# A change to a kernel

A Trainium2 kernel in Tile for eight cores. Each change is traced through the code before it is run; then its result is given, and at the end why.

## The inputs

From the reference program:

~~~python
D_MODEL = 1024
BATCH = 1
SEQ = 256
DEPTH = 1
HEAD_DIM = 64
N_HEADS_MOBA = 8
N_HEADS_RWKV = 8
W_MOBA = N_HEADS_MOBA * HEAD_DIM
W_RWKV = N_HEADS_RWKV * HEAD_DIM
MOBA_BLOCK = 256
MOBA_TOPK = 3
Q_CHUNK = 32
NUM_BUCKETS = 32
MAX_DISTANCE = 1024
D_FF = 2816
DECAY_LORA = 64
AAA_LORA = 64
GATE_LORA = 160
RMS_EPS = 1e-6
GN_EPS = HEAD_DIM * 1e-5
IN_COLS = 3 * W_MOBA + 3 * W_RWKV + 2 * D_MODEL
kernel_name = "hybrid_moba_rwkv7_macaron"
_drawn_inputs = setup_float32
def setup_float32(seed: int = 0) -> dict:
    key = jax.random.key(0)
    ks = iter(jax.random.split(key, 48))
    L, D = DEPTH, D_MODEL
    nrm = lambda shape, s: s * jax.random.normal(next(ks), shape, jnp.float32)
    uni = lambda shape, lo, hi: jax.random.uniform(next(ks), shape, jnp.float32, lo, hi)
    return {
        "x": jax.random.normal(next(ks), (BATCH, SEQ, D), jnp.float32),
        "rel_bias": nrm((NUM_BUCKETS, N_HEADS_MOBA), 0.1),
        "norm_ffn1": 1.0 + nrm((L, D), 0.05),
        "ffn1_gate": _dense(next(ks), (L, D, D_FF), D),
        "ffn1_up": _dense(next(ks), (L, D, D_FF), D),
        "ffn1_down": _dense(next(ks), (L, D_FF, D), D_FF),
        "norm_mix": 1.0 + nrm((L, D), 0.05),
        "w_in": _dense(next(ks), (L, D, IN_COLS), D),
        "mix_rkv": uni((L, 3, W_RWKV), 0.0, 1.0),
        "mix_wag": uni((L, 3, D), 0.0, 1.0),
        "w_lora_a": _dense(next(ks), (L, D, DECAY_LORA), D),
        "w_lora_b": _dense(next(ks), (L, DECAY_LORA, W_RWKV), DECAY_LORA, 0.1),
        "w0": uni((L, W_RWKV), -6.5, -1.5),
        "a_lora_a": _dense(next(ks), (L, D, AAA_LORA), D),
        "a_lora_b": _dense(next(ks), (L, AAA_LORA, W_RWKV), AAA_LORA, 0.1),
        "a0": nrm((L, W_RWKV), 0.1),
        "g_lora_a": _dense(next(ks), (L, D, GATE_LORA), D),
        "g_lora_b": _dense(next(ks), (L, GATE_LORA, W_RWKV), GATE_LORA),
        "k_k": 0.85 + nrm((L, W_RWKV), 0.05),
        "k_a": 1.0 + nrm((L, W_RWKV), 0.05),
        "r_k": nrm((L, N_HEADS_RWKV, HEAD_DIM), 0.1),
        "ln_x_w": 1.0 + nrm((L, W_RWKV), 0.05),
        "ln_x_b": nrm((L, W_RWKV), 0.02),
        "proj_a": _dense(next(ks), (L, W_MOBA, D), W_MOBA),
        "proj_b": _dense(next(ks), (L, W_RWKV, D), W_RWKV),
        "w_out": _dense(next(ks), (L, D, D), D),
        "norm_ffn2": 1.0 + nrm((L, D), 0.05),
        "ffn2_gate": _dense(next(ks), (L, D, D_FF), D),
        "ffn2_up": _dense(next(ks), (L, D, D_FF), D),
        "ffn2_down": _dense(next(ks), (L, D_FF, D), D_FF),
        "norm_final": 1.0 + nrm((D,), 0.05),
    }
def setup_float32(seed=0):
    import zlib
    import numpy as np
    out = dict(_drawn_inputs(seed))
    spreads = {}
    factors = {'rel_bias': 6.669,
     'w_lora_a': 8.0,
     'w_lora_b': 8.0,
     'a_lora_a': 4.762,
     'a_lora_b': 4.783,
     'a0': 4.563,
     'k_k': 5.559,
     'k_a': 3.994,
     'ln_x_w': 4.118,
     'ln_x_b': 8.0,
     'norm_ffn2': 2.935}
    for name, (base, spread) in spreads.items():
        noise = np.random.default_rng([zlib.crc32(name.encode()), seed]).standard_normal(out[name].shape)
        drawn = base * np.exp(spread * noise) if base else spread * noise
        out[name] = __import__('jax').numpy.asarray(drawn.astype(out[name].dtype))
    for name, factor in factors.items():
        out[name] = (out[name] * factor).astype(out[name].dtype)
    return out
def setup_inputs():
    return {k: jnp.asarray(v).astype(jnp.bfloat16) for k, v in setup_float32(0).items()}
~~~

## The kernel

This version passes the check below. Parts that the changes do not touch are left out, as marked.

~~~python
import math
import numpy as np
import ml_dtypes
import concourse.bass as bass
import concourse.tile as tile
from concourse import mybir
C8 = ("core_a", "core_b", "hbm")
def input_shard_spec():
    return {
        "rel_bias": (None, C8),
        "ffn1_gate": (None, None, C8),
        "ffn1_up": (None, None, C8),
        "ffn1_down": (None, None, C8),
        "ffn2_gate": (None, None, C8),
        "ffn2_up": (None, None, C8),
        "ffn2_down": (None, None, C8),
        "mix_rkv": (None, None, C8),
        "w_lora_a": (None, C8, None),
        "a_lora_a": (None, C8, None),
        "w_lora_b": (None, None, C8),
        "a_lora_b": (None, None, C8),
        "g_lora_b": (None, None, C8),
# ... lines 23 to 36 left out
BF = mybir.dt.bfloat16
F32 = mybir.dt.float32
OP = mybir.AluOpType
ACTF = mybir.ActivationFunctionType
KAP = 0.5 * math.exp(-0.5)
NEG = -1e30
def _bucket(d):
    if d < 16:
        return d
    starts = [16, 21, 27, 35, 46, 59, 77, 99, 128, 166, 216]
    b = 15
    for s in starts:
        if d >= s:
            b += 1
    return b
def _consts():
# ... lines 53 to 57 left out
    def add(name, m):
        nonlocal off
        full = np.zeros((128, m.shape[1]), np.float32)
        full[: m.shape[0]] = m
        cols[name] = (off, m.shape[1])
        off += m.shape[1]
        mats.append(full)
    add("eye", eye)
    add("two", 2.0 * eye)
    bd = eye.copy()
    bd[:64, :64] -= 1.0 / 64
    bd = bd[:, :64].copy()
    bd2 = np.zeros((128, 128), np.float32)
    bd2[:64, :64] = bd[:64]
# ... lines 72 to 75 left out
    blk[64:, 64:] = 1.0 / 64
    add("mean64", blk)
    bc = np.zeros((128, 2), np.float32)
    bc[:64, 0] = 1.0
# ... lines 80 to 94 left out
def kernel(tc, ins, outs):
    nc = tc.nc
    V, A, PE, SP, PL = nc.vector, nc.scalar, nc.tensor, nc.sync, nc.gpsimd
# ... lines 98 to 100 left out
    NC = carr.shape[1]
    CE = 256
    CM = cc_["lm4"][0]
    Wd = ins
    with tc.sbuf_pool(name="sb", bufs=1) as pool, tc.psum_pool(name="ps", bufs=1) as pp, \
            tc.tile_pool(name="dr", bufs=1, space=bass.MemoryType.DRAM) as dp, tc.manual_schedule():
        def sb(name, shape, dt=BF):
            return pool.tile(shape, dt, name=name)
        def ps(tag, name, shape, dt=F32):
            return pp.tile(shape, dt, tag=f"b{tag}", name=name)
        def mm(out, l, r, start, stop):
            PE.matmul(out, lhsT=l, rhs=r, start=start, stop=stop, skip_group_check=True)
        def lnexp():
            A.preload_act_table_set("natural_log_exp_and_others")
        MS = [(0, 128), (128, 128), (256, 96)]
        rA = [sb(f"rA{m}", [w, 8, 256]) for m, (o, w) in enumerate(MS)]
        rB = [sb(f"rB{m}", [w, 8, 256]) for m, (o, w) in enumerate(MS)]
        recv2t = sb("recv2", [128, 8, 288])
        recv2 = recv2t[:, :, 32:288]
        recg = sb("recg", [128, 8, 64])
        lwa = sb("lwa", [128, 8, 128])
# ... lines 122 to 128 left out
        HV = [slice(0, 128), slice(128, 256)]
        slots = {}
        for h in range(2):
            for m in range(3):
                slots["A", h, m] = rA[m][:, :, HV[h]]
                slots["B", h, m] = rB[m][:, :, HV[h]]
            slots["2", h] = recv2[:, :, HV[h]]
            slots["4", h] = recv4[:, :, HV[h]]
            slots["5", h] = recv5[:, :, HV[h]]
# ... lines 138 to 146 left out
        A.dma_start(out=cst[:, 0:CE], in_=cdram[:, 0:CE])
        SP.dma_start(out=row1[:], in_=Wd["norm_ffn1"][0, :].rearrange("(f p) -> f p", p=128))
        SP.dma_start(out=xt[:, 1, :], in_=Wd["x"][0, 128:256, :])
        lnexp()
        def cn(name, rows=128):
            o, w = cc_[name]
            return cst[0:rows, o:o + w]
# ... lines 154 to 159 left out
        def hcols(m):
            return bass.DynSlice(m, 128, step=2) if m < 2 else slice(256, 352)
        def load_down(tag, d, gate=None):
            v = d[0, :, :].rearrange("(r c) f -> c r f", r=8)
            t01 = sb(f"d{tag}01", [128, 8, 256])
            t2 = sb(f"d{tag}2", [96, 8, 128])
            if gate is not None:
                for t in (t01, t2):
                    V.tensor_copy(t[0:1, 0, 0:1], gate)
            SP.dma_start(out=t01[:], in_=d[0, :, :].rearrange("(r c) f -> r c f", r=8)[:, 0:256, :].rearrange("r (j m) f -> j r (m f)", m=2))
            SP.dma_start(out=t2[:], in_=v[256:352, :, :])
            return [t01[:, :, 0:128], t01[:, :, 128:256], t2[:]]
# ... lines 172 to 210 left out
        lb = sb("lb", [128, 64])
        w6 = sb("w6", [128, 8, 384])
        lgb1 = sb("lgb1", [128, 64])
        lgb2 = sb("lgb2", [32, 64])
# ... lines 215 to 221 left out
        def load_w6(i):
            SP.dma_start(out=w6[:, :, 64 * i:64 * i + 64], in_=win[:, :, bass.ds(pid * 64 + W6OFF[i], 64)])
        incs = {}
        def gather(key, src):
            incs[key] = cc.remote_dma_broadcast_einops(slots[key], src, remote_sem=cc.sems[names.index(key)], repeat="R p f -> S p R f")
        def wait(key):
            cc.wait_inc(cc.sems[names.index(key)], incs[key], acquire=[slots[key]])
        wcount = [0]
        def warm(bank, dep, n):
            wcount[0] += 1
            pw_ = ps(bank, f"warm{wcount[0]}", [128, 256])
            for _ in range(n):
                mm(pw_[0:128, :], dep[:, 0:128], dep, True, True)
        warm(3, zer[:], 8)
        psv = ps(2, "psv", [128, 16], BF)
        PE.transpose(psv[:, 0:8], row1[:], cn("eye")[0:8, 0:8])
        V1 = sb("V1", [128, 8], F32)
        junk = sb("junk", [128, 1024])
# ... lines 240 to 250 left out
        for i in range(2):
            for f4 in range(2):
                pt = ps(4 + 2 * i + f4, f"pt{i}{f4}", [128, 4, 128])
                for j in range(4):
                    f = 4 * f4 + j
                    PE.matmul(pt[:, j, :], lhsT=xt[:, i, 128 * f:128 * f + 128], rhs=cn("eye"), start=True, stop=True)
                if i == 1 and f4 == 1:
                    for t in range(2):
                        V.tensor_scalar(dg[:, t, :], cn("eye"), rs1[:, t:t + 1], None, OP.mult)
                V.tensor_tensor(hT[:, 4 * f4:4 * f4 + 4, 128 * i:128 * i + 128], pt[:], V1[:, 4 * f4:4 * f4 + 4].unsqueeze(2).to_broadcast([128, 4, 128]), OP.mult)
        rn1 = sb("rn1", [128, 256], F32)
        def ffn_bank(tag, h, m):
            return ps(3 * h + m, f"gu{tag}{h}{m}", [128, 2, 128])
        def ffn_mm(p, h, m, j, src, wgt, ks=range(8)):
            o, w = MS[m]
            for k in ks:
                mm(p[0:w, j, :], wgt[:, k, hcols(m)], src[:, k, HV[h]], j == 0 and k == 0, k == 7)
        def ffn_us(tag, h, m, p, rstd):
            o, w = MS[m]
            us = sb(f"us{tag}{h}{m}", [128, 2, 128])
            sv = sb(f"sv{tag}{h}{m}", [128, 128])
            V.tensor_tensor(us[0:w, :, :], p[0:w, :, :], rstd[0:w, HV[h]].unsqueeze(1).to_broadcast([w, 2, 128]), OP.mult)
            A.activation(sv[0:w, :], us[0:w, 0, :], ACTF.Silu)
            return tag, h, m, us, sv
        def ffn_hd(t):
            tag, h, m, us, sv = t
            o, w = MS[m]
            hd = sb(f"hid{tag}{h}{m}", [w, 128])
            V.tensor_tensor(hd[:], us[0:w, 1, :], sv[0:w, :], OP.mult)
            gather((tag, h, m), hd[:])
            return hd
        def down(tag, h, rr, dw, pd, start):
            for m in range(3):
                wait((tag, h, m))
                for r in range(8):
                    mm(pd[:], dw[m][:, r, :], rr[m][:, r, HV[h]], start and m == 0 and r == 0, m == 2 and r == 7)
        gu = {}
        for h in range(2):
            for m in range(3):
                gu[h, m] = ffn_bank("A", h, m)
        for ks in (range(4), range(4, 8)):
            for m in range(3):
                ffn_mm(gu[0, m], 0, m, 0, hT, g1w, ks)
        prx = ps(6, "prx", [128, 256])
        for i in range(2):
            PE.matmul(prx[:, 128 * i:128 * i + 128], lhsT=onesb[:], rhs=dg[:, i, :], start=True, stop=True)
        V.tensor_copy(rn1[:], prx[:])
        for m in range(2):
            ffn_mm(gu[1, m], 1, m, 0, hT, g1w)
        us = {}
        for m in range(2):
            ffn_mm(gu[0, m], 0, m, 1, hT, u1w, range(4))
        def up(h, m):
            ffn_mm(gu[h, m], h, m, 1, hT, u1w, range(4, 8) if h == 0 and m < 2 else range(8))
            us[h, m] = ffn_us("A", h, m, gu[h, m], rn1)
        up(0, 0)
        up(0, 1)
        ffn_hd(us[0, 0])
        up(0, 2)
        ffn_hd(us[0, 1])
        up(1, 0)
        ffn_hd(us[0, 2])
        up(1, 1)
        ffn_hd(us[1, 0])
        ffn_hd(us[1, 1])
        pv2 = ps(0, "pv2", [128, 32], BF)
        ffn_mm(gu[1, 2], 1, 2, 0, hT, g1w)
        up(1, 2)
        hd = ffn_hd(us[1, 2])
        PE.transpose(pv2[:, 0:27], rows[:], cn("eye")[0:27, 0:27])
        gather("L", lws[:])
        lnexp()
        VB = sb("VB", [128, 27], F32)
        V.tensor_copy(VB[:], pv2[:, 0:27])
        pss = ps(1, "pss", [128, 16])
        for h in range(2):
            PE.matmul(pss[64 * h:64 * h + 64, 0:10], lhsT=srow[:], rhs=cn("eye")[0:10, 0:10], start=True, stop=True)
        VS = sb("VS", [128, 16], F32)
        V.tensor_copy(VS[:, 0:10], pss[:, 0:10])
        rbw = sb("rbw", [33, 128])
        V.tensor_copy(rbw[:], rb[:].to_broadcast([33, 128]))
        px = [ps(6 + h, f"px1{h}", [128, 128]) for h in range(2)]
        for h in range(2):
            mm(px[h][:], xt[:, h, bass.ds(ppid * 128, 128)], cn("two"), True, False)
        pv = ps(2, "pv", [128, 384])
        m1b = sb("m1b", [128, 24])
        m2b = sb("m2b", [128, 24])
        m1 = sb("m1", [128, 24], F32)
        V.tensor_scalar(m1[:], VB[:, 3:27], -1.0, 1.0, OP.mult, OP.add)
        V.tensor_copy(m2b[:], VB[:, 3:27])
        V.tensor_copy(m1b[:], m1[:])
        lw2 = sb("lw2", [128, 8, 128])
        def fold_wa(eng, dst, mv, a, k0=0, k1=8):
            eng.tensor_tensor(dst[:, k0:k1, 64 * a:64 * a + 64], lwa[:, k0:k1, 64 * a:64 * a + 64], mv[:, 8 * a + k0:8 * a + k1].unsqueeze(2).to_broadcast([128, k1 - k0, 64]), OP.mult)
        VH = sb("VH", [128, 3], F32)
        V.tensor_scalar(VH[:, 2:3], VB[:, 1:2], 0.5, None, OP.mult)
        V.tensor_scalar(VS[:, 10:13], VS[:, 7:10], -1.0, 1.0, OP.mult, OP.add)
        V.tensor_scalar(VS[:, 13:14], VS[:, 3:4], 0.5, None, OP.mult)
        V.tensor_scalar(VS[:, 14:15], VS[:, 3:4], -0.5, 1.0, OP.mult, OP.add)
        V.tensor_scalar(VH[:, 0:2], VS[:, 0:2], 0.5, None, OP.mult)
        rk_b = sb("rk_b", [128, 64])
        V.tensor_copy(rk_b[:], VS[:, 6:7].to_broadcast([128, 64]))
        V.memset(recv2t[:, :, 0:32], 0.0)
        V.memset(rmt[:, 0:32], 0.0)
        V.memset(tgx[:], 0.0)
        gvec = sb("gvec", [128, 384])
        gdr = dp.tile([128, 384], BF, name="gdr")
        x1f = sb("x1f", [128, 256])
        x1g = sb("x1g", [128, 256])
        x1q = sb("x1q", [128, 256])
        x1fg = sb("x1fg", [128, 256], F32)
        def partial(sq, bank, key):
            pq = ps(bank, f"pq{key}", [128, 2])
            for j in range(2):
                PE.matmul(pq[:, j:j + 1], lhsT=sq[:, 128 * j:128 * j + 128], rhs=onecol[:], start=True, stop=True)
            sp_ = sb(f"sp{key}", [128, 2])
            V.tensor_copy(sp_[:], pq[:])
            gather(key, sp_[:])
        down("A", 0, rA, d1w, px[0], False)
        V.tensor_scalar(x1g[:, HV[0]], px[0][:], 0.5, VB[:, 0:1], OP.mult, OP.mult)
        gather(("2", 0), x1g[:, HV[0]])
        A.activation(x1q[:, HV[0]], px[0][:], ACTF.Square, scale=0.5)
        down("A", 1, rA, d1w, px[1], False)
        V.tensor_scalar(x1g[:, HV[1]], px[1][:], 0.5, VB[:, 0:1], OP.mult, OP.mult)
        gather(("2", 1), x1g[:, HV[1]])
        A.activation(x1q[:, HV[1]], px[1][:], ACTF.Square, scale=0.5)
        wait("L")
        V.tensor_copy(w6[0:1, 0, :].rearrange("p (s c) -> p s c", c=64)[:, :, 0], x1g[0:1, 128:134])
        fold_wa(V, lw2, m2b, 0, 0, 4)
        partial(x1q, 5, "s2")
        V.tensor_copy(cst[0:1, CE:CE + 1], x1g[0:1, 0:1])
        fold_wa(V, lw2, m2b, 0, 4, 8)
        fold_wa(V, lw2, m2b, 1)
        PE.matmul(pv[:], lhsT=rbw[:], rhs=ohs[:], start=True, stop=True)
        for h in range(2):
            A.activation(x1f[:, HV[h]], px[h][:], ACTF.Copy, scale=0.5)
        A.dma_start(out=lb[0:64, :], in_=Wd["w_lora_b"][0, :, :])
        A.dma_start(out=lb[64:128, :], in_=Wd["a_lora_b"][0, :, :])
        A.copy(gvec[:], pv[:])
        load_w6(0)
        load_w6(1)
        for i in (2, 3, 4):
            load_w6(i)
        SP.dma_start(out=cst[:, CE:CM], in_=cdram[:, CE:CM])
        load_w6(5)
        lpid = PL.partition_id()
        wait(("2", 0))
        HS = [slice(0, 64), slice(64, 128)]
        CS = [slice(0, 128), slice(128, 256)]
        def mm8(out, w, src, start=True, stop=True, ks=range(8)):
            for k in ks:
                mm(out, w[:, k, :], src[:, k, :], start and k == 0, stop and k == 7)
        pwa = [ps(0, "pwa0", [128, 256]), ps(1, "pwa1", [128, 256])]
        def pwa_mm(h, i):
            w_ = (lwa, lw2)[i]
            for k in range(8):
                mm(pwa[i][:, HV[h]], w_[:, k, :], recv2[:, k, HV[h]], h == 0 and k == 0, h == 1 and k == 7)
        def rstd_bc(tag, s_, bank):
            l_ = sb(f"ls{tag}", [128, 2], F32)
            r_ = sb(f"rc{tag}", [128, 2], F32)
            A.activation(l_[:], s_[:], ACTF.Ln, scale=1.0 / 1024, bias=eps[:, 0:1])
            A.activation(r_[:], l_[:], ACTF.Exp, scale=-0.5)
            dd = sb(f"dd{tag}", [128, 2, 128])
            pr = ps(bank, f"pr{tag}", [128, 256])
            for j in range(2):
                V.tensor_scalar(dd[:, j, :], cn("eye"), r_[:, j:j + 1], None, OP.mult)
                PE.matmul(pr[:, 128 * j:128 * j + 128], lhsT=onesb[:], rhs=dd[:, j, :], start=True, stop=True)
            return pr, r_
# ... lines 419 to 426 left out
        G = sb("G", [128, 256])
# ... lines 428 to 445 left out
        V.memset(rmc[0:64, 0:1], 1.0)
        A.copy(rm, prm[:])
        A.copy(rmc[64:128, :], prm[64:128, 127:256])
        A.copy(rmc[0:64, 1:129], prm[0:64, 0:128])
        A.preload_act_table_set("exp_and_others")
        def split_start(bank, name, n):
            p = ps(bank, name, [128, n, 129])
            mm(p[:, :, 0], zer[:, 0:128], zer[:, 0:n], True, False)
            return p
        def split_proj(p, i, c0, src):
            for k in range(8):
                mm(p[0:64, i, 1:129], w6[:, k, c0:c0 + 64], src[:, k, 0:128], False, k == 7)
                mm(p[64:128, i, 0:129], w6[:, k, c0:c0 + 64], src[:, k, 127:256], False, k == 7)
        pk = split_start(2, "pk", 1)
        split_proj(pk, 0, 0, recv2)
        prv = split_start(3, "prv", 2)
        split_proj(prv, 0, 64, recv2)
        pka = ps(4, "pka", [128, 256])
        kav = sb("kav", [128, 256])
        pq_ = ps(2, "pqa", [64, 256])
        qa = sb("qa", [64, 256])
        wa1 = sb("wa1", [128, 256])
        wa2 = sb("wa2", [128, 257])
        V.memset(wa2[:, 0:1], 0.0)
        cx = sb("cx", [128, 129], F32)
        V.memset(cx[:, 0:1], -128.0)
        V.tensor_tensor(wa1[:], pwa[0][:], rm[:], OP.mult)
        V.tensor_tensor(wa2[:, 1:257], pwa[1][:], rm[:], OP.mult)
        V.tensor_tensor(wa1[:], wa1[:], wa2[:, 1:257], OP.subtract)
        hwa = sb("hwa", [128, 256])
        V.tensor_tensor(hwa[:], wa1[:], wa2[:, 0:256], OP.add)
        A.activation(hwa[0:64, :], hwa[0:64, :], ACTF.Tanh)
        pzw = ps(5, "pzw", [128, 128])
        pza = ps(7, "pza", [128, 128])
        for c in range(2):
            PE.matmul(pza[64 * c:64 * c + 64, :], lhsT=lb[64:128, :], rhs=hwa[64:128, 128 * c:128 * c + 128], start=True, stop=True)
        for c in range(2):
            PE.matmul(pzw[64 * c:64 * c + 64, :], lhsT=lb[0:64, :], rhs=hwa[0:64, 128 * c:128 * c + 128], start=True, stop=True)
        split_proj(prv, 1, 128, recv2)
        tk = sb("tk", [128, 129])
        uk = sb("uk", [128, 129])
        kmix = sb("kmix", [128, 128])
        thw = sb("thw", [128, 128], F32)
        tha = sb("tha", [128, 128])
        V.tensor_tensor(tk[:], pk[:, 0, :], rmc[:], OP.mult)
        trv = sb("trv", [128, 2, 129])
        V.tensor_scalar(uk[:], tk[:], VS[:, 8:9], None, OP.mult)
        A.activation(thw[:], pzw[:], ACTF.Tanh, scale=0.5, bias=VH[:, 0:1])
        A.activation(tha[:], pza[:], ACTF.Tanh, scale=0.5, bias=VH[:, 1:2])
        V.scalar_tensor_tensor(kmix[:], tk[:, 1:129], VS[:, 11:12], uk[:, 0:128], OP.mult, OP.add)
        kkr = sb("kkr", [128, 128])
        V.tensor_scalar(kkr[:], kmix[:], VS[:, 2:3], None, OP.mult)
        V.tensor_tensor_scan(cx[:, 1:129], thw[:], ones[:], -128.0, OP.add, OP.add)
        E = sb("E", [128, 129])
        Ef = sb("Ef", [128, 1], F32)
        Ei = sb("Ei", [128, 128])
        kk2 = sb("kk2", [128, 128])
        A.activation(kk2[:], kkr[:], ACTF.Square)
        A.activation(E[:], cx[:], ACTF.Exp, scale=-KAP)
        A.activation(Ei[:], cx[:, 1:129], ACTF.Exp, scale=KAP)
        pn = ps(0, "pn", [128, 2])
        PE.matmul(pn[:], lhsT=kk2[:], rhs=cn("bcol"), start=True, stop=True)
        mm8(pka[:], w6[:, :, 192:320], recv2, ks=range(0, 3))
        nmx = sb("nmx", [128, 2], F32)
        nn = sb("nn", [128, 2], F32)
        aa = sb("aa", [128, 128])
        V.tensor_scalar(aa[:], tha[:], 0.5, 0.5, OP.mult, OP.add)
        kka = sb("kka", [128, 128])
        V.tensor_tensor(kka[:], kkr[:], aa[:], OP.mult)
        ar = sb("ar", [128, 2, 128])
        V.scalar_tensor_tensor(ar[:, 0, :], kkr[:], -1.0, E[:, 0:128], OP.mult, OP.mult)
        bt = sb("bt", [128, 128])
        V.tensor_scalar(nmx[:], pn[:], 1e-24, None, OP.max)
        V.tensor_tensor(bt[:], kka[:], Ei[:], OP.mult)
        V.reciprocal(nn[:], nmx[:])
        V.tensor_tensor(trv[:], prv[:], rmc[:].unsqueeze(1).to_broadcast([128, 2, 129]), OP.mult)
        hm = sb("hm", [128, 8, 33])
        xg = sb("xg", [128, 8, 32])
        own = bass.ds(lpid * 32 + 31, 33)
        PL.tensor_tensor(hm[:], recv2t[:, :, own], rmt[:, own].unsqueeze(1).to_broadcast([128, 8, 33]), OP.mult)
        PL.tensor_tensor(xg[:], hm[:, :, 0:32], hm[:, :, 1:33], OP.subtract)
        PL.tensor_tensor(xg[:], xg[:], m2b[:, 16:24].unsqueeze(2).to_broadcast([128, 8, 32]), OP.mult)
        PL.tensor_tensor(xg[:], xg[:], hm[:, :, 1:33], OP.add)
        f1 = sb("f1", [128, 128])
        kp = sb("kp", [128, 128])
        kt = sb("kt", [128, 128])
        PL.tensor_scalar(f1[:], tha[:], VS[:, 13:14], VS[:, 14:15], OP.mult, OP.add)
        PL.tensor_tensor(kp[:], kmix[:], f1[:], OP.mult)
        PL.tensor_tensor(kt[:], kp[:], Ei[:], OP.mult)
        Bm = [sb(f"Bm{c}", [128, 256]) for c in range(2)]
        T = [sb(f"T{c}", [128, 2, 128]) for c in range(2)]
        Xs = [sb(f"Xs{c}", [128, 128]) for c in range(2)]
        tm = [sb(f"tm{c}", [128, 128]) for c in range(2)]
        pbs = [ps(6 + c, f"pb{c}", [128, 128]) for c in range(2)]
        for c in range(2):
            PE.matmul(pbs[c][:], lhsT=bt[HS[c], :], rhs=ar[HS[c], 0, :], start=True, stop=True)
        mm8(pka[:], w6[:, :, 192:320], recv2, ks=range(3, 8))
        pTs = [ps(c, f"pT{c}", [128, 2, 128]) for c in range(2)]
        for c in range(2):
            for j in range(2):
                mm(pTs[c][:, j, :], cn("eye"), cn("eye"), j == 0, False)
        urv = sb("urv", [128, 2, 129])
        rce = sb("rce", [128, 2], F32)
        A.activation(urv[:, 0, :], trv[:, 0, :], ACTF.Copy, scale=VS[:, 7:8])
        for c in range(2):
            V.scalar_tensor_tensor(tm[c][:], pbs[c][:], nn[:, c:c + 1], cn("um1"), OP.mult, OP.mult)
        for c in range(2):
            V.scalar_tensor_tensor(Bm[c][:, 0:128], pbs[c][:], nn[:, c:c + 1], cn("us"), OP.mult, OP.mult)
        for c in range(2):
            mm(pTs[c][:, 0, :], tm[c][:], cn("eye"), False, True)
            mm(pTs[c][:, 1, :], cn("eye"), tm[c][:], False, True)
            A.copy(T[c][:], pTs[c][:])
        A.activation(urv[:, 1, :], trv[:, 1, :], ACTF.Copy, scale=VS[:, 9:10])
        A.copy(kav[64:128, :], pka[64:128, :])
        mm8(pq_[:], w6[:, :, 320:384], recv2, ks=range(0, 2))
        rmix = sb("rmix", [128, 128])
        V.scalar_tensor_tensor(rmix[:], trv[:, 0, 1:129], VS[:, 10:11], urv[:, 0, 0:128], OP.mult, OP.add)
        V.tensor_tensor(ar[:, 1, :], rmix[:], E[:, 1:129], OP.mult)
        def level(m, fd=(), fm=(), fe=()):
            pX = [ps(6 + c, f"pX{m}{c}", [128, 128]) for c in range(2)]
            pY = [ps(c, f"pY{m}{c}", [128, 2, 128]) for c in range(2)]
            for c in range(2):
                PE.matmul(pX[c][:], lhsT=Bm[c][:, 0:128], rhs=T[c][:, 0, :], start=True, stop=True)
                V.tensor_tensor(Xs[c][:], pX[c][:], cn(f"lm{m}"), OP.mult)
            for c in range(2):
                if m < 64:
                    mm(pY[c][:], cn("eye"), T[c][:], True, False)
                else:
                    mm(pY[c][:, 1, :], cn("eye"), T[c][:, 1, :], True, False)
            for f in fd:
                f()
            for c in range(2):
                if m < 64:
                    mm(pY[c][:, 0, :], T[c][:, 1, :], Xs[c][:], False, True)
                mm(pY[c][:, 1, :], Xs[c][:], T[c][:, 1, :], False, True)
                if m < 64:
                    A.copy(T[c][:], pY[c][:])
                else:
                    A.copy(T[c][:, 1, :], pY[c][:, 1, :])
                for f in (fm if c == 0 else fe):
                    f()
        bh = sb("bh", [128, 2, 128])
        DC = math.exp(-128.0 * KAP)
        def d_bh():
            V.tensor_scalar(Ef[:], E[:, 128:129], DC, None, OP.mult)
            V.tensor_scalar(bh[64:128, 0, :], bt[0:64, :], Ef[0:64, :], None, OP.mult)
            V.tensor_scalar(bh[64:128, 1, :], kt[0:64, :], Ef[0:64, :], None, OP.mult)
            PL.tensor_tensor(rkp[:], rmix[:], kp[:], OP.mult)
        vmix = sb("vmix", [128, 128])
        rkp = sb("rkp", [128, 128])
        VC = sb("VC", [128, 2, 64])
        VA = sb("VA", [128, 2, 64])
        Km = [sb(f"Km{c}", [128, 256]) for c in range(2)]
        usui = cst[:, cc_["us"][0]:cc_["us"][0] + 256]
        Pn = sb("Pn", [128, 2, 256])
        mx = sb("mx", [128, 2], F32)
        sm = sb("sm", [128, 2], F32)
        rc = sb("rc", [128, 2], F32)
        Ls = [sb(f"L{i}", [128, 128 * (i + 1)], F32) for i in range(2)]
        Pe = [sb(f"Pe{i}", [128, 128 * (i + 1)]) for i in range(2)]
        PT = sb("PT", [128, 3, 128])
        Ya = sb("Ya", [128, 128])
        XB = sb("XB", [128, 256])
        XK = sb("XK", [128, 256])
        W = sb("W", [128, 4, 64])
        sgx = sb("sgx", [128, 64])
        tab = sb("tab", [128, 2, 256], F32)
        bank = {}
        bulk_list = []
        def mk_gab():
            pgab = bank["pgab"] = ps(2, "pgab", [128, 2, 256])
            for j in range(2):
                for k in range(8):
                    bulk_list.append((pgab[:, j, :], wgab[:, k, 128 * j:128 * j + 128], recv2[:, k, :], j == 0 and k == 0, k == 7))
        def bulk(n):
            for _ in range(min(n, len(bulk_list))):
                mm(*bulk_list.pop(0))
        def d_ka():
            V.tensor_tensor(kav[0:64, :], pka[0:64, :], rm[0:64, :], OP.mult)
            V.tensor_scalar(rce[:], rcm[:], 0.125, None, OP.mult)
        def d_uv():
            PL.tensor_scalar(vmix[:], trv[:, 1, 1:129], VS[:, 12:13], None, OP.mult)
            PL.tensor_tensor(vmix[:], vmix[:], urv[:, 1, 0:128], OP.add)
        def p_km():
            bank["km"] = [ps(5, "pkm0", [128, 256]), ps(3, "pkm1", [128, 256])]
            for c in range(2):
                PE.matmul(bank["km"][c][:], lhsT=kt[HS[c], :], rhs=ar[HS[c], :, :], start=True, stop=True)
        def d_km(c):
            V.tensor_tensor(Km[c][:], bank["km"][c][:], usui, OP.mult)
        def p_s():
            pS = bank["pS"] = ps(4, "pS", [128, 2, 256])
            for i in range(2):
                n = 128 * (i + 1)
                PE.matmul(pS[:, i, 0:n], lhsT=qa[:, CS[i]], rhs=kav[0:64, 0:n], start=True, stop=True)
        def d_s(i):
            pS = bank["pS"]
            n = 128 * (i + 1)
            g0 = 128 if i == 0 else 0
            V.scalar_tensor_tensor(Ls[i][:], pS[:, i, 0:n], rce[:, i:i + 1], G[:, g0:g0 + n], OP.mult, OP.add)
        def d_mx(i):
            V.tensor_reduce(mx[:, i:i + 1], Ls[i][:], mybir.AxisListType.X, OP.max, negate=True)
        def p_v():
            pvc = bank["pvc"] = ps(5, "pvc", [128, 2, 2, 64])
            PE.matmul(pvc[:, 0, :, :], lhsT=vmix[:], rhs=cn("cent"), start=True, stop=True)
            for c in range(2):
                PE.matmul(pvc[:, 1, c, :], lhsT=kav[64:128, CS[c]], rhs=cn("eye")[64:128, 64:128], start=True, stop=True)
        def a_v():
            A.copy(VC[:], bank["pvc"][:, 0, :, :])
        def a_va():
            for c in range(2):
                A.activation(VA[:, c, :], bank["pvc"][:, 1, c, :], ACTF.Copy, scale=rcm[:, c:c + 1])
        def a_sm(i):
            A.activation(Pe[i][:], Ls[i][:], ACTF.Exp, bias=mx[:, i:i + 1], accum_out=sm[:, i:i + 1])
        def d_sm(i):
            n = 128 * (i + 1)
            V.reciprocal(rc[:, i:i + 1], sm[:, i:i + 1])
            V.tensor_scalar(Pn[:, i, 0:n], Pe[i][:], rc[:, i:i + 1], None, OP.mult)
        def p_x():
            pxb = ps(3, "pxb", [128, 2, 256])
            PE.matmul(pxb[:, 0, :], lhsT=bh[64:128, 0, :], rhs=ar[64:128, :, :], start=True, stop=True)
            PE.matmul(pxb[:, 1, :], lhsT=bh[64:128, 1, :], rhs=ar[64:128, :, :], start=True, stop=True)
            bank["pxb"] = pxb
        def a_xb():
            A.activation(XB[:], bank["pxb"][:, 0, :], ACTF.Copy, scale=nn[:, 0:1])
        def a_xk():
            A.copy(XK[:], bank["pxb"][:, 1, :])
        def p_w0():
            pw0 = bank["pw0"] = ps(3, "pw0", [128, 64])
            PE.matmul(pw0[:, 0:64], lhsT=Km[0][:, 0:128], rhs=VC[:, 0, :], start=True, stop=True)
        def p_qb():
            pw0 = bank["pw0b"] = ps(3, "pw0b", [128, 128])
            PE.matmul(pw0[:], lhsT=bt[HS[0], :], rhs=ar[HS[0], 1, :], start=True, stop=True)
            pw1 = bank["pw1"] = ps(5, "pw1", [128, 128])
            PE.matmul(pw1[:], lhsT=bt[HS[1], :], rhs=ar[HS[1], 1, :], start=True, stop=True)
        def d_w0():
            V.tensor_copy(W[:, 0, :], bank["pw0"][:, 0:64])
        def d_qb(c):
            V.scalar_tensor_tensor(Bm[c][:, 128:256], bank["pw0b"][:] if c == 0 else bank["pw1"][:], nn[:, c:c + 1], cn("ui"), OP.mult, OP.mult)
        def p_t():
            psT = ps(4, "psT", [128, 3, 128], BF)
            nb = 0
            for i in range(2):
                for j in range(i + 1):
                    PE.transpose(psT[:, nb, :], Pn[:, i, CS[j]], cn("eye"))
                    nb += 1
            bank["psT"] = psT
        def a_t():
            A.copy(PT[:], bank["psT"][:])
        def p_ya():
            pya = ps(4, "pya", [128, 128])
            PE.matmul(pya[0:64, :], lhsT=VA[:, 0, :], rhs=PT[:, 0, :], start=True, stop=True)
            PE.matmul(pya[64:128, :], lhsT=VA[:, 0, :], rhs=PT[:, 1, :], start=True, stop=False)
            PE.matmul(pya[64:128, :], lhsT=VA[:, 1, :], rhs=PT[:, 2, :], start=False, stop=True)
            bank["pya"] = pya
        def a_ya():
            V.tensor_copy(Ya[:], bank["pya"][:])
            gather("8", Ya[:])
        def u2_gate(h, src):
            V.tensor_copy(u2w[0:1, 4 * h, 0:1], src[0:1, 0:1])
            SP.dma_start(out=u2w[:, 4 * h:4 * h + 4, :], in_=Wd["ffn2_up"][0, :, :].rearrange("(k p) c -> p k c", p=128)[:, 4 * h:4 * h + 4, :])
        def a_tab():
            for j in range(2):
                V.tensor_tensor(tab[:, j, :], bank["pgab"][:, j, :], rm[:], OP.mult)
                A.activation(tab[:, j, :], tab[:, j, :], ACTF.Tanh, scale=0.5)
        def p_gl():
            pgx = bank["pgx"] = ps(5, "pgx", [128, 64])
            for k in range(8):
                mm(pgx[:, 0:32], lg[:, k, 0:128], xg[:, k, :], k == 0, False)
        def p_gl2():
            pgx = bank["pgx"]
            for k in range(8):
                mm(pgx[0:32, 32:64], lg[:, k, 128:160], xg[:, k, :], False, k == 7)
        def a_gl():
            pgx = bank["pgx"]
            A.activation(tgx[:, 0:32], pgx[:, 0:32], ACTF.Tanh, scale=0.5)
            A.activation(tgx[0:32, 32:64], pgx[0:32, 32:64], ACTF.Tanh, scale=0.5)
            V.tensor_scalar(sgx[:], tgx[:], 0.5, 0.5, OP.mult, OP.add)
            gather("g", sgx[:])
        def p_bn():
            pbn = bank["pbn"] = [ps(3 + 2 * c, f"pbn{c}", [128, 128]) for c in range(2)]
            for c in range(2):
                PE.matmul(pbn[c][HS[c], :], lhsT=rk_b[HS[c], :], rhs=rkp[HS[c], :], start=True, stop=True)
        B = lambda n: (lambda: bulk(n))
        L = lambda f, *a: (lambda: f(*a))
        pqm = lambda a, b: L(mm8, pq_[:], w6[:, :, 320:384], recv2, True, True, range(a, b))
        level(2, (p_km,), (), (pqm(2, 5), d_ka, L(d_km, 0), d_uv))
        mk_gab()
        level(4, (pqm(5, 8), L(A.copy, qa[:], pq_[:])), (), (p_gl, p_s, L(d_km, 1), d_bh, L(d_s, 0)))
        level(8, (p_gl2,), (), (p_x, L(d_s, 1), L(d_mx, 0), L(d_mx, 1), a_gl, a_xb, a_xk))
        level(16, (p_v, ), (), (B(2), L(a_sm, 0), L(a_sm, 1)))
        level(32, (B(2), ), (), (B(3), L(d_sm, 0), L(d_sm, 1), a_v, a_va))
        level(64, (p_w0, p_t, d_w0), (), (B(2), a_t,))
        pwo = ps(6, "pwo", [128, 64])
        PE.matmul(pwo[:], lhsT=T[0][:, 1, :], rhs=W[:, 0, :], start=True, stop=True)
        V.tensor_copy(W[:, 1, :], pwo[:])
        lnexp()
        p_qb()
        d_qb(0)
        pwb = ps(7, "pwb", [128, 64])
        PE.matmul(pwb[:], lhsT=Km[1][:, 0:128], rhs=VC[:, 1, :], start=True, stop=False)
        PE.matmul(pwb[:], lhsT=XK[:, 0:128], rhs=VC[:, 0, :], start=False, stop=False)
        PE.matmul(pwb[:], lhsT=XB[:, 0:128], rhs=W[:, 1, :], start=False, stop=True)
        V.tensor_copy(W[:, 2, :], pwb[:])
        d_qb(1)
        p_ya()
        wait("g")
        pgg = ps(1, "pgg", [128, 128])
        def p_gg(c):
            pv_ = pgg[HS[c], :].rearrange("p (r t) -> p r t", r=4)
            PE.matmul(pv_, lhsT=lgb2[:], rhs=recg[0:32, 4 * c:4 * c + 4, 32:64], start=True, stop=False)
            PE.matmul(pv_, lhsT=lgb1[:], rhs=recg[:, 4 * c:4 * c + 4, 0:32], start=False, stop=True)
        p_gg(0)
        a_ya()
        pwc = ps(6, "pwc", [128, 64])
        PE.matmul(pwc[:], lhsT=T[1][:, 1, :], rhs=W[:, 2, :], start=True, stop=True)
        V.tensor_copy(W[:, 3, :], pwc[:])
        u2_gate(0, Ya)
        p_gg(1)
        p_bn()
        py = ps(0, "py", [128, 128])
        PE.matmul(py[0:64, :], lhsT=VC[:, 0, :], rhs=Km[0][:, 128:256], start=True, stop=False)
        PE.matmul(py[0:64, :], lhsT=W[:, 1, :], rhs=Bm[0][:, 128:256], start=False, stop=True)
        PE.matmul(py[64:128, :], lhsT=VC[:, 1, :], rhs=Km[1][:, 128:256], start=True, stop=False)
        PE.matmul(py[64:128, :], lhsT=VC[:, 0, :], rhs=XK[:, 128:256], start=False, stop=False)
        PE.matmul(py[64:128, :], lhsT=W[:, 1, :], rhs=XB[:, 128:256], start=False, stop=False)
        PE.matmul(py[64:128, :], lhsT=W[:, 3, :], rhs=Bm[1][:, 128:256], start=False, stop=True)
        ysq = sb("ysq", [128, 128])
        A.activation(ysq[:], py[:], ACTF.Square)
        pvr = ps(7, "pvr", [128, 128])
        PE.matmul(pvr[:], lhsT=cn("mean64"), rhs=ysq[:], start=True, stop=True)
        bulk(16)
        gbv = sb("gbv", [128, 128], F32)
        gw = sb("gw", [128, 128], F32)
        for c in range(2):
            V.tensor_tensor(gbv[HS[c], :], bank["pbn"][c][HS[c], :], vmix[HS[c], :], OP.mult)
        V.tensor_scalar(gw[:], pgg[:], VS[:, 4:5], None, OP.mult)
        V.scalar_tensor_tensor(gbv[:], gbv[:], VS[:, 5:6], pgg[:], OP.add, OP.mult)
        yg = sb("yg", [128, 128], F32)
        V.tensor_tensor(yg[:], py[:], gw[:], OP.mult)
        lv = sb("lv", [128, 128], F32)
        rv = sb("rv", [128, 128], F32)
        A.activation(lv[:], pvr[:], ACTF.Ln, bias=eps[:, 1:2])
        A.activation(rv[:], lv[:], ACTF.Exp, scale=-0.5)
        V.tensor_tensor(yg[:], yg[:], rv[:], OP.mult)
        Yb = sb("Yb", [128, 128])
        V.tensor_tensor(Yb[:], yg[:], gbv[:], OP.add)
        gather("3", Yb[:])
        V.tensor_copy(u2w[0:1, 4, 0:1], Yb[0:1, 0:1])
        SP.dma_start(out=u2w[:, 4:8, :], in_=Wd["ffn2_up"][0, :, :].rearrange("(k p) c -> p k c", p=128)[:, 4:8, :])
        A.preload_act_table_set("exp_and_others")
        bulk(16)
        wait("8")
        def proj(banks, name, w, src):
            o = [ps(banks[c], f"{name}{c}", [128, 128]) for c in range(2)]
            for c in range(2):
                for r in range(8):
                    PE.matmul(o[c][:], lhsT=w[HS[c], r, :], rhs=src[HS[c], r, :], start=(r == 0), stop=(r == 7))
            return o
        a_tab()
        lnexp()
        pma = proj((3, 4), "pma", pa2, recv8)
        mA = sb("mA", [128, 256], F32)
        for c in range(2):
            V.scalar_tensor_tensor(mA[:, CS[c]], tab[:, 0, CS[c]], 1.0, pma[c][:], OP.add, OP.mult)
        warm(1, recv2[:, 0, :], 4)
        wait("3")
        pmb = proj((5, 7), "pmb", pb2, recv3)
        mB = sb("mB", [128, 256], F32)
        mg = sb("mg", [128, 256])
        for c in range(2):
            V.scalar_tensor_tensor(mB[:, CS[c]], tab[:, 1, CS[c]], 1.0, pmb[c][:], OP.add, OP.mult)
            V.tensor_tensor(mg[:, CS[c]], mA[:, CS[c]], mB[:, CS[c]], OP.add)
            gather(("4", c), mg[:, CS[c]])
        po = [ps(h, f"po{h}", [128, 128]) for h in range(2)]
        for h in range(2):
            mm(po[h][:], cn("two"), x1f[:, HV[h]], True, False)
        warm(2, recv2[:, 0, :], 11)
        dgf = sb("dgf", [128, 128])
        V.tensor_scalar(dgf[:], cn("eye"), VB[:, 2:3], None, OP.mult)
        pnf = ps(3, "pnf", [128, 128])
        mm(pnf[:], onesb[:], dgf[:], True, True)
        nfb = sb("nfb", [128, 128], F32)
        V.tensor_scalar(nfb[:], pnf[:], 0.5, None, OP.mult)
        x2f = sb("x2f", [128, 256])
        x2g = sb("x2g", [128, 256])
        x2q = sb("x2q", [128, 256])
        for h in range(2):
            wait(("4", h))
            for k in range(8):
                mm(po[h][:], wo[:, k, :], recv4[:, k, HV[h]], False, k == 7)
            V.tensor_scalar(x2g[:, HV[h]], po[h][:], VH[:, 2:3], None, OP.mult)
            gather(("5", h), x2g[:, HV[h]])
            A.activation(x2q[:, HV[h]], po[h][:], ACTF.Square, scale=0.5)
            A.activation(x2f[:, HV[h]], po[h][:], ACTF.Copy, scale=0.5)
        warm(6, recv2[:, 0, :], 3)
        partial(x2q, 7, "s5")
        d2w = load_down("2", Wd["ffn2_down"], x2g[0:1, 128:129])
        warm(6, recv2[:, 0, :], 2)
        rn = sb("rn", [128, 256], F32)
        gu = {}
# ... lines 846 to 879 left out
        for h in range(2):
            mm(px3[h][:], x2f[:, HV[h]], cn("two"), True, False)
        for h in range(2):
            for m in range(3):
# ... lines 884 to 900 left out
~~~

## The check

Each version is built for the chip and then run in the instruction-level simulator with its race detector on. The run must end, and the outputs must be finite and agree with the reference within bounds. A version can fail by a data race, a semaphore race, a deadlock, NaN or inf, wrong values, a read of memory that it has not written, or a refusal by the build. The simulator fills memory that was never written with NaN and refuses most reads of bytes that still belong to an earlier tile. Tile gives a tile its slot at its first write; tiles of one tag take their slots in the order in which the code first writes them, while other ready work may be reordered; a deadlock over slots is found when the kernel is built.

## Change 1, to the kernel above

~~~diff
--- before.py
+++ after.py
@@ -503,9 +503,10 @@
         A.activation(kk2[:], kkr[:], ACTF.Square)
         A.activation(E[:], cx[:], ACTF.Exp, scale=-KAP)
         A.activation(Ei[:], cx[:, 1:129], ACTF.Exp, scale=KAP)
+        mm8(pka[:], w6[:, :, 192:320], recv2, ks=range(0, 3))
         pn = ps(0, "pn", [128, 2])
         PE.matmul(pn[:], lhsT=kk2[:], rhs=cn("bcol"), start=True, stop=True)
-        mm8(pka[:], w6[:, :, 192:320], recv2, ks=range(0, 3))
+        mm8(pka[:], w6[:, :, 192:320], recv2, ks=range(3, 6))
         nmx = sb("nmx", [128, 2], F32)
         nn = sb("nn", [128, 2], F32)
         aa = sb("aa", [128, 128])
@@ -539,11 +540,11 @@
         pbs = [ps(6 + c, f"pb{c}", [128, 128]) for c in range(2)]
         for c in range(2):
             PE.matmul(pbs[c][:], lhsT=bt[HS[c], :], rhs=ar[HS[c], 0, :], start=True, stop=True)
-        mm8(pka[:], w6[:, :, 192:320], recv2, ks=range(3, 8))
         pTs = [ps(c, f"pT{c}", [128, 2, 128]) for c in range(2)]
         for c in range(2):
             for j in range(2):
                 mm(pTs[c][:, j, :], cn("eye"), cn("eye"), j == 0, False)
+        mm8(pka[:], w6[:, :, 192:320], recv2, ks=range(6, 7))
         urv = sb("urv", [128, 2, 129])
         rce = sb("rce", [128, 2], F32)
         A.activation(urv[:, 0, :], trv[:, 0, :], ACTF.Copy, scale=VS[:, 7:8])
@@ -557,7 +558,8 @@
             A.copy(T[c][:], pTs[c][:])
         A.activation(urv[:, 1, :], trv[:, 1, :], ACTF.Copy, scale=VS[:, 9:10])
         A.copy(kav[64:128, :], pka[64:128, :])
-        mm8(pq_[:], w6[:, :, 320:384], recv2, ks=range(0, 2))
+        mm8(pka[:], w6[:, :, 192:320], recv2, ks=range(7, 8))
+        mm8(pq_[:], w6[:, :, 320:384], recv2, ks=range(0, 3))
         rmix = sb("rmix", [128, 128])
         V.scalar_tensor_tensor(rmix[:], trv[:, 0, 1:129], VS[:, 10:11], urv[:, 0, 0:128], OP.mult, OP.add)
         V.tensor_tensor(ar[:, 1, :], rmix[:], E[:, 1:129], OP.mult)
@@ -721,23 +723,28 @@
             A.activation(tgx[0:32, 32:64], pgx[0:32, 32:64], ACTF.Tanh, scale=0.5)
             V.tensor_scalar(sgx[:], tgx[:], 0.5, 0.5, OP.mult, OP.add)
             gather("g", sgx[:])
+        gbv = sb("gbv", [128, 128], F32)
         def p_bn():
-            pbn = bank["pbn"] = [ps(3 + 2 * c, f"pbn{c}", [128, 128]) for c in range(2)]
+            pbn = bank["pbn"] = [ps(3 + c, f"pbn{c}", [128, 128]) for c in range(2)]
             for c in range(2):
                 PE.matmul(pbn[c][HS[c], :], lhsT=rk_b[HS[c], :], rhs=rkp[HS[c], :], start=True, stop=True)
+        def d_bn():
+            for c in range(2):
+                V.tensor_tensor(gbv[HS[c], :], bank["pbn"][c][HS[c], :], vmix[HS[c], :], OP.mult)
         B = lambda n: (lambda: bulk(n))
         L = lambda f, *a: (lambda: f(*a))
         pqm = lambda a, b: L(mm8, pq_[:], w6[:, :, 320:384], recv2, True, True, range(a, b))
-        level(2, (p_km,), (), (pqm(2, 5), d_ka, L(d_km, 0), d_uv))
+        level(2, (p_km,), (), (pqm(3, 6), d_ka, L(d_km, 0), d_uv))
         mk_gab()
-        level(4, (pqm(5, 8), L(A.copy, qa[:], pq_[:])), (), (p_gl, p_s, L(d_km, 1), d_bh, L(d_s, 0)))
-        level(8, (p_gl2,), (), (p_x, L(d_s, 1), L(d_mx, 0), L(d_mx, 1), a_gl, a_xb, a_xk))
-        level(16, (p_v, ), (), (B(2), L(a_sm, 0), L(a_sm, 1)))
-        level(32, (B(2), ), (), (B(3), L(d_sm, 0), L(d_sm, 1), a_v, a_va))
-        level(64, (p_w0, p_t, d_w0), (), (B(2), a_t,))
+        level(4, (), (), (pqm(6, 8), L(A.copy, qa[:], pq_[:]), L(d_km, 1), d_bh))
+        level(8, (), (), (p_s, p_gl, p_gl2, L(d_s, 0), L(d_s, 1)))
+        level(16, (p_x,), (), (p_v, L(d_mx, 0), L(d_mx, 1), a_gl, a_xb, a_xk))
+        level(32, (), (), (p_bn, B(1), L(a_sm, 0), L(a_sm, 1), a_v))
+        level(64, (p_w0, L(d_sm, 0)), (), (B(2), d_w0, L(d_sm, 1), p_t, a_va, d_bn))
         pwo = ps(6, "pwo", [128, 64])
         PE.matmul(pwo[:], lhsT=T[0][:, 1, :], rhs=W[:, 0, :], start=True, stop=True)
         V.tensor_copy(W[:, 1, :], pwo[:])
+        a_t()
         lnexp()
         p_qb()
         d_qb(0)
@@ -760,8 +767,6 @@
         PE.matmul(pwc[:], lhsT=T[1][:, 1, :], rhs=W[:, 2, :], start=True, stop=True)
         V.tensor_copy(W[:, 3, :], pwc[:])
         u2_gate(0, Ya)
-        p_gg(1)
-        p_bn()
         py = ps(0, "py", [128, 128])
         PE.matmul(py[0:64, :], lhsT=VC[:, 0, :], rhs=Km[0][:, 128:256], start=True, stop=False)
         PE.matmul(py[0:64, :], lhsT=W[:, 1, :], rhs=Bm[0][:, 128:256], start=False, stop=True)
@@ -769,15 +774,13 @@
         PE.matmul(py[64:128, :], lhsT=VC[:, 0, :], rhs=XK[:, 128:256], start=False, stop=False)
         PE.matmul(py[64:128, :], lhsT=W[:, 1, :], rhs=XB[:, 128:256], start=False, stop=False)
         PE.matmul(py[64:128, :], lhsT=W[:, 3, :], rhs=Bm[1][:, 128:256], start=False, stop=True)
+        p_gg(1)
         ysq = sb("ysq", [128, 128])
         A.activation(ysq[:], py[:], ACTF.Square)
         pvr = ps(7, "pvr", [128, 128])
         PE.matmul(pvr[:], lhsT=cn("mean64"), rhs=ysq[:], start=True, stop=True)
         bulk(16)
-        gbv = sb("gbv", [128, 128], F32)
         gw = sb("gw", [128, 128], F32)
-        for c in range(2):
-            V.tensor_tensor(gbv[HS[c], :], bank["pbn"][c][HS[c], :], vmix[HS[c], :], OP.mult)
         V.tensor_scalar(gw[:], pgg[:], VS[:, 4:5], None, OP.mult)
         V.scalar_tensor_tensor(gbv[:], gbv[:], VS[:, 5:6], pgg[:], OP.add, OP.mult)
         yg = sb("yg", [128, 128], F32)
~~~

### Trace

1. The hunks in order.
 - Hunk 1: `pka` (tag b4) gets k 0–2 before `pn` (b0) and k 3–5 after it.
 - Hunk 2: k 3–7 is removed after `pbs`; k=6 alone goes after the eye matmuls of `pTs` (b0, b1).
 - Hunk 3: k=7 of `pka` goes after `A.copy(kav[64:128, :], pka[64:128, :])`; `pq_` (b2) gets k 0–2.
 - Hunk 4: `gbv` is allocated earlier; `pbn` moves from b3/b5 to b3/b4; `d_bn` is new; the fillers of all `level` calls are re-dealt, touching b2, b3, b4, b5; `a_t()` follows `W[:, 1, :]`.
 - Hunks 5 and 6: `p_gg(1)` goes after `py`; the old `p_bn()` call and `gbv` loop are removed.

2. Are the k ranges complete? `pka`: 0–2, 3–5, 6, 7. `mm8` gives start only at k=0 and stop only at k=7, so there are eight terms in one group. `pq_`: 0–2, then `pqm(3, 6)`, then `pqm(6, 8)`, again eight, with the copy into `qa` after the last. Nothing is lost or repeated.

3. Does each reader of `pka` follow all eight terms? `d_ka` in level 2 reads rows 0–63 after k=7, so K is whole. Rows 64–127 are read by `A.copy(kav[64:128, :], pka[64:128, :])`, written before `mm8(pka[:], ..., ks=range(7, 8))`. Dependencies follow code order: the copy waits for k=6, and k=7 waits for the copy. The copy is therefore ordered, but takes seven of eight terms.

4. Is `kav[64:128]` mended later? `d_ka` writes only `kav[0:64, :]`. `p_v` transposes `kav[64:128, CS[c]]` into `pvc`, `a_va` makes `VA`, and `p_ya` multiplies it by `PT`. The MoBA values lack 128 of 1024 contraction rows, roughly a third of their size in root mean square. They are finite numbers. The Trainium skill's PSUM page allows a synchronised read of a partial sum in mid-group, so the chip raises nothing. This is a certain wrong value if the kernel gets to run.

5. Next, the slots; bufs=1, so one tag holds one live tile. Tag b2: `pk`, `pq_`, `pgab`. `mk_gab` only makes the tile; its first write is `B(1)` in level 32, after `qa` is copied in level 4. Clean.

6. Tag b5: `pkm0` is read by `d_km(0)` in level 2. `pgx` is written in level 8 by `p_gl`, `p_gl2`, and read by `a_gl` in level 16. The fillers there run `p_v` first, which writes `pvc` on b5, then `d_mx`, then `a_gl`. So `pvc` needs a release whose reader stands later in the code. Does that close a loop? ScalarE reaches `a_gl` after `A.copy(T[c][:], pY[c][:])`, whose matmuls precede `p_v`; VectorE has `d_mx`, which needs only `Ls`. Neither needs `pvc`, so with engine queues alone TensorE merely stalls until `a_gl` has read.

7. Tag b4: `pka`, `pS` (read by `d_s` in level 8), `pbn1` in level 32, then `psT` in level 64. `p_t` stands before `d_bn`, so `psT` waits for `d_bn`. By itself this is again a stall, since `d_bn` needs only `pbn` and `vmix`.

8. Tag b3: `pkm1` is read by `d_km(1)` in level 4; `pxb` is written in level 16 and read there by `a_xb`, `a_xk`. Then level 32 writes `pbn0` through `p_bn`. Level 64 has `(p_w0, L(d_sm, 0))` before its second matmuls and `(B(2), d_w0, L(d_sm, 1), p_t, a_va, d_bn)` at the end. `p_w0` writes `pw0` on b3.

9. Follow that chain. TensorE's `p_w0` needs b3, still held by `pbn0`. The only reader of `pbn0` is `d_bn`, `V.tensor_tensor(gbv[HS[c], :], bank["pbn"][c][HS[c], :], ...)`. VectorE's order as written is `d_sm(0)`, `d_w0`, `d_sm(1)`, `d_bn`. `d_w0` is `V.tensor_copy(W[:, 0, :], bank["pw0"][:, 0:64])`, which needs `p_w0`. So `p_w0` waits for `d_bn`, `d_bn` sits behind `d_w0`, and `d_w0` waits for `p_w0`. The PSUM page calls the VectorE queue strict FIFO, so the queue cannot step over `d_w0`.

10. Could the scheduler place `d_bn` ahead of `d_w0`? `d_bn` is ready once `vmix` and `pbn` are. The kernel runs inside `tc.manual_schedule()`, and its fillers are dealt by hand, which points to the written order being kept. If ready work may still move under it, the loop opens and step 4 decides. The printed lines do not settle this, but a hand order is the likelier reading. In the old code `p_bn` came after `d_qb(0)` and `d_qb(1)` had read b3 and b5, so no loop existed.

11. Remaining places. `gbv` is fully written by the two row halves of `d_bn` before `scalar_tensor_tensor` reads it; `rkp` comes from `d_bh` in level 4, before `p_bn`. `a_t` reads `psT` before `p_ya` reuses b4. `p_gg(1)` still follows `wait("g")` and precedes `gw`. `p_x` uses `bh` from level 4. `a_sm` follows `d_mx`. All operands keep legal engines and memories; no GpSimd instruction touches PSUM.

12. Two faults stand. The b3 circle `p_w0` → `d_bn` → `d_w0` → `p_w0` would be met while the kernel is built, provided VectorE keeps the written order. The truncated `kav[64:128]` is certain on any schedule that runs, and would show as wrong values. The forecast is a deadlock over the slot of tag b3, with wrong values as the alternative should the scheduler lift `d_bn`.

Verdict before the run: it deadlocks (chance of passing: 3 in 100).

### Result

The version deadlocked.

~~~text
concourse.bass_interp.DeadlockException: Deadlock detected!
Tile pw0_940 (needed by I-941, InstMatmult from kernel.py::676) is waiting for a slot of tag 'b3' of pool 'ps' (bufs=1); all of that tag's slots are held by pbn0_922.
If the tiles on a line above must be live at the same time, raise bufs= for their tag or give some of them another tag.
Core 0, ins I-944, InstMatmult from kernel.py::112 deadlocked waiting for instruction I-941, InstMatmult from kernel.py::676 to start in instruction I-944
Core 0, ins I-945, InstTensorCopy from kernel.py::586 deadlocked waiting for instruction I-944, InstMatmult from kernel.py::112 to complete in instruction I-945
Core 0, ins I-946, InstMatmult from kernel.py::112 deadlocked waiting for instruction I-944, InstMatmult from kernel.py::112 to start in instruction I-946
Core 0, ins I-947, InstTensorCopy from kernel.py::586 deadlocked waiting for instruction I-946, InstMatmult from kernel.py::112 to complete in instruction I-947
Core 0, ins I-947, InstTensorCopy from kernel.py::586 deadlocked waiting for instruction I-945, InstTensorCopy from kernel.py::586 to start in instruction I-947
Core 0, ins I-948, InstMatmult from kernel.py::112 deadlocked waiting for instruction I-946, InstMatmult from kernel.py::112 to start in instruction I-948
Core 0, ins I-950, InstTensorCopy from kernel.py::683 deadlocked waiting for instruction I-941, InstMatmult from kernel.py::676 to complete in instruction I-950
Core 0, ins I-951, InstReciprocal from kernel.py::663 deadlocked waiting for instruction I-950, InstTensorCopy from kernel.py::683 to start in instruction I-951
Core 0, ins I-952, InstTensorScalarPtr from kernel.py::664 deadlocked waiting for instruction I-951, InstReciprocal from /opt
~~~

## Trying a fix

Step 9 found it: I-941 is `p_w0`, whose `pw0_940` lacks tag 'b3' while `pbn0_922` awaits `d_bn`; I-950 is `d_w0`, queued ahead. The repair reads `pbn` before `p_w0`. Step 3's `kav` fault is mended too: its copy now follows k=7. The message ends cut.

~~~diff
--- before.py
+++ after.py
@@ -558,6 +558,6 @@
             A.copy(T[c][:], pTs[c][:])
         A.activation(urv[:, 1, :], trv[:, 1, :], ACTF.Copy, scale=VS[:, 9:10])
+        mm8(pka[:], w6[:, :, 192:320], recv2, ks=range(7, 8))
         A.copy(kav[64:128, :], pka[64:128, :])
-        mm8(pka[:], w6[:, :, 192:320], recv2, ks=range(7, 8))
         mm8(pq_[:], w6[:, :, 320:384], recv2, ks=range(0, 3))
         rmix = sb("rmix", [128, 128])
@@ -741,5 +741,5 @@
         level(16, (p_x,), (), (p_v, L(d_mx, 0), L(d_mx, 1), a_gl, a_xb, a_xk))
         level(32, (), (), (p_bn, B(1), L(a_sm, 0), L(a_sm, 1), a_v))
-        level(64, (p_w0, L(d_sm, 0)), (), (B(2), d_w0, L(d_sm, 1), p_t, a_va, d_bn))
+        level(64, (d_bn, p_w0, L(d_sm, 0)), (), (B(2), d_w0, L(d_sm, 1), p_t, a_va))
         pwo = ps(6, "pwo", [128, 64])
         PE.matmul(pwo[:], lhsT=T[0][:, 1, :], rhs=W[:, 0, :], start=True, stop=True)
~~~

`d_bn` needs only `vmix` and the `pbn` products of level 32, so VectorE can free b3 before `p_w0` and b4 before `p_t`. The `kav` copy takes all eight terms and still precedes `p_v`. On b5, `pvc` waits for `a_gl`, which does not depend on it. The 35 bulk slots cover 32 products. No storage is added. The remaining risk is a left-out line or a fault after level 64 that the deadlock hid. Chance of passing: 90 in 100.

The patched version passed the check.

The pass confirms that the patched version builds and gives right values in the simulator; it was not run on a chip. The patch cures the circle and keeps the change. `p_w0`, and TensorE's work behind it, wait for `d_bn` as they did in change 1, but `d_bn` no longer stands behind `d_w0`; the `kav` copy waits for k=7, as it did before change 1. The `kav` mend was not run alone. On "The 35 bulk slots cover 32 products": `mk_gab` lists 2 × 8 = 16.

## Why change 1 failed

The deciding rule comes from the code, `bufs=1` with one slot per tag, and from the message: the slot is held until its tile's readers are done, and each engine keeps the written order here. Before the change, `p_bn` was called after level 64 and after both `d_qb` calls, so `pw0` had been written and read before `pbn0` asked for b3.

On a chip. The build stops while the instructions are being ordered, so no program exists and nothing reaches a chip.

The trace in hindsight. Step 9 decided it, and its circle on b3 is the one reported. Step 10 left open whether "ready work may still move" and guessed that the hand order holds; I-951, likely the reciprocal of `d_sm(1)`, waits for I-950 to start, which it does not need for data, so VectorE did not pass `d_w0`. The stalls of steps 6 and 7 were not in the circle, and the b5 stall of step 6 remains in the patched version, which passed. The second fault, of steps 3 and 4, never ran, since the build stopped first. The patched version does not have it: k=7 now precedes the copy into `kav[64:128, :]`.

To carry over. When a producer on a `bufs=1` tag is moved earlier in a hand-ordered schedule, find the next tile of that tag and check that no reader of the old tile stands, on its own engine, behind an instruction that needs the new tile, directly or through other instructions.
